# A change to a kernel

A Trainium2 kernel in raw Bass. Each change is traced through the code before it is run; then its result is given, and at the end why.

## The inputs

From the reference program:

~~~python
D_MODEL = 1024
BATCH = 1
SEQ = 512
DEPTH = 2
CHUNK = 64
Q_BLOCK = 128
CONV_K = 4
EPS = 1e-6
GLA_HEADS = 4
GLA_DK = 64
GLA_DV = 128
GLA_QK = GLA_HEADS * GLA_DK
GLA_WIDTH = GLA_HEADS * GLA_DV
GLA_GATE_RANK = 16
GLA_GATE_TEMP = 16.0
DIFF_HEADS = 4
DIFF_DH = 64
DIFF_DV = 2 * DIFF_DH
DIFF_QK = DIFF_HEADS * 2 * DIFF_DH
DIFF_WIDTH = DIFF_HEADS * DIFF_DV
MIX_WIDTH = GLA_WIDTH + DIFF_WIDTH
GLA_CONV_WIDTH = 2 * GLA_QK + GLA_WIDTH
SPLIT_SIZES = (GLA_QK, GLA_QK, GLA_WIDTH, GLA_GATE_RANK, GLA_WIDTH,
               DIFF_QK, DIFF_QK, DIFF_WIDTH, DIFF_WIDTH)
IN_WIDTH = 2 * GLA_QK + 2 * GLA_WIDTH + GLA_GATE_RANK + 2 * DIFF_QK + 2 * DIFF_WIDTH
DEPTH_2 = 1
CHUNK_2 = 128
A_WIDTH = D_MODEL
A_HEADS = 8
A_HEAD_DIM = A_WIDTH // A_HEADS
B_WIDTH = D_MODEL
B_GROUPS = 16
B_GROUP_DIM = B_WIDTH // B_GROUPS
CONV_WIDTH = 3
D_FF = ((8 * D_MODEL // 3 + 127) // 128) * 128
N_IN = 2 * A_WIDTH + 3 * B_WIDTH + 2 * D_MODEL
_drawn_inputs = setup_inputs
def setup_inputs(seed=0):
    out = dict(first_inputs(seed))
    for name, value in second_inputs(seed + 1).items():
        if name != "x":
            out[name + "_2"] = value
    return out
def setup_inputs(seed=0):
    import zlib
    import numpy as np
    out = dict(_drawn_inputs(seed))
    spreads = {}
    factors = {'norm_g': 7.128,
     'w_gk': 3.165,
     'b_gk': 8.0,
     'gla_norm_g': 8.0,
     'qn_g': 8.0,
     'kn_g': 8.0,
     'lam_q1': 5.909,
     'lam_k1': 4.574,
     'lam_q2': 4.798,
     'lam_k2': 6.183,
     'diff_norm_g': 8.0,
     'sgu_norm_2': 200.0,
     'sgu_b_2': 200.0,
     'ffn2_norm_2': 83.912,
     'ffn1_norm_2': 8.0,
     'ffn1_w_in_2': 2.867,
     'ffn1_w_out_2': 2.875,
     'mix_norm_2': 5.925}
    for name, (base, spread) in spreads.items():
        noise = np.random.default_rng([zlib.crc32(name.encode()), seed]).standard_normal(out[name].shape)
        drawn = base * np.exp(spread * noise) if base else spread * noise
        out[name] = __import__('jax').numpy.asarray(drawn.astype(out[name].dtype))
    for name, factor in factors.items():
        out[name] = (out[name] * factor).astype(out[name].dtype)
    return out
~~~

## The kernel

This version passes the check below. Parts that the changes do not touch are left out, as marked.

~~~python
import math
from contextlib import ExitStack
import numpy as np
import concourse.bass as bass
import concourse.mybir as mybir
F32 = mybir.dt.float32
F32R = mybir.dt.float32r
ALU = mybir.AluOpType
ACT = mybir.ActivationFunctionType
AX_X = mybir.AxisListType.X
P = 128
D = 1024
S = 512
KT = D // P
TB = S // P
EPS = 1e-6
LAYERS = 2
# ... lines 18 to 22 left out
CONV_K = 4
GLA_QK = 256
WIDTH = 512
D_FF = 2816
FT = D_FF // P
FH = FT // 2
CW = 16 * P
FW = FH * P
NEG = -1.0e30
L_CONV, L_Q, L_K, L_V, L_Z, L_OUT = 4, 2, 2, 2, 4, 4
L_UNITS = L_Q + L_K + L_V + L_CONV + L_Z + L_OUT
# ... lines 34 to 37 left out
UNIT0 = {"layer0": 0, "layer1": L_UNITS, "ffn1": 2 * L_UNITS}
# ... lines 39 to 44 left out
LATE_SETS = (((0, 2 * D, 2 * D + D), (1, 0, D)), ((1, D, 3 * D),))
ADA_LATE = len(LATE_SETS) * KT
LATE_BUFS = 3
ADA_COLS = 4
ADA_BLOCK = 256
def layer_order():
    parts = [("part", stage, j, p) for stage, n in
             (("conv", L_CONV), ("k", L_K), ("q", L_Q), ("v", L_V), ("z", L_Z))
             for j in range(n) for p in range(4)]
# ... lines 54 to 60 stand in the diff
        put(2 * m + 2, "conv", m)
    put(14, "conv_act", range(0, 4))
    put(19, "conv_act", range(4, KT))
    put(21, "k_sums", 0)
    put(21, "turn_k")
    for tb in range(TB):
        put(21 + tb, "turn_v", tb)
    put(25, "k_sums", 1)
# ... lines 69 to 93 left out
    put(53, "mix", 1)
    put(53, "diff_root")
    put(54, "mix", 2)
    put(54, "mix", 3)
    for tb in range(TB):
        put(55, "gated_r", 1, tb)
    for tb in range(TB):
        put(55, "gated_z", 1, tb)
    order = []
# ... lines 103 to 113 stand in the diff
PART0 = {"conv": 0, "k": L_CONV, "q": L_CONV + L_K, "v": L_CONV + L_K + L_Q,
         "z": L_CONV + L_Q + L_K + L_V}
def emptied(unit, t):
    return 2 * (unit // 2) + 3 + t
# ... lines 118 to 124 left out
def build(nc, ins, out):
    ctx = ExitStack()
    with ctx:
        def sem(name):
            return ctx.enter_context(nc.semaphore(name))
# ... lines 130 to 137 left out
        def sb(name, shape, dt=F32):
            n = (4 * int(np.prod(shape[1:])) + 31) // 32 * 32
            t = at(name, shape, dt, cursor[0])
            cursor[0] += n
            return t
        ps = ctx.enter_context(nc.psum_tensor("ps", [P, 8, 512], F32))
        x = sb("x", [P, KT, S])
        xh = sb("xh", [P, KT, S], F32R)
        xl = sb("xl", [P, KT, S], F32R)
        raw = [sb(f"raw{u}", [P, CW]) for u in range(2)]
        wh = [sb(f"wh{u}", [P, CW], F32R) for u in range(2)]
        wl = [sb(f"wl{u}", [P, CW], F32R) for u in range(2)]
        ones = sb("ones", [P, P])
        ident = sb("ident", [P, P])
        later = sb("later", [P, P])
# ... lines 153 to 158 stand in the diff
        sq = sb("sq", [P, 2, S])
        tmp = sb("tmp", [P, 2, S])
        diag = sq[:, 1].rearrange("p (b c) -> p b c", b=TB)
        norm_sd = sb("norm_sd", [P, TB])
        norm_r = sb("norm_r", [P, TB])
        mod = sb("mod", [P, LAYERS, 24])
        b_ada = sb("b_ada", [P, LAYERS, 24])
        norm_g = sb("norm_g", [P, LAYERS, KT])
        gains = sb("gains", [P, 4, KT])
# ... lines 168 to 181 left out
        c_wide = sb("c_wide", [P, KT, 32])
# ... lines 183 to 194 left out
        u_in = place("u_in", [P, KT, S + CONV_K - 1])
        at_conv = cursor[0]
        conv = place("conv", [P, KT, S])
# ... lines 198 to 259 left out
        raw_landed = [sem(f"raw_landed{u}") for u in range(2)]
# ... lines 261 to 264 left out
        tile_done = sem("tile_done")
        banks_free = [sem(f"banks_free{u}") for u in range(2)]
# ... lines 267 to 272 left out
        ada_landed = [sem(f"ada_landed{b}") for b in range(D // ADA_BLOCK)]
        late_landed = [sem(f"late_landed{n}") for n in range(LATE_BUFS)]
        late_used = sem("late_used")
        consts = sem("consts")
        dve_step = sem("dve_step")
        act_step = sem("act_step")
        pool_step = sem("pool_step")
        c_ready = sem("c_ready")
# ... lines 281 to 286 stand in the diff
        ada_read = sem("ada_read")
        lam_ready = sem("lam_ready")
        lam_exp = sem("lam_exp")
        x_ready = sem("x_ready")
        sq_ready = sem("sq_ready")
        sq_used = sem("sq_used")
        sumsq_ready = sem("sumsq_ready")
        norm_ss = sem("norm_ss")
        norm_root = sem("norm_root")
        diag_ready = sem("diag_ready")
        norm_bc = sem("norm_bc")
        tmp_ready = sem("tmp_ready")
        high_ready = sem("high_ready")
        low_ready = sem("low_ready")
# ... lines 301 to 358 left out
        sgu_free = sem("sgu_free")
        m_sig = sem("m_sig")
        m_sig_used = sem("m_sig_used")
        y_ready = sem("y_ready")
# ... lines 363 to 369 stand in the diff
        block = ctx.enter_context(nc.Block())
        segments = []
        for l in range(LAYERS):
            segments += [(ins[f"layer{l}_stream"], L_UNITS, CW)]
        segments += [(ins["ffn1_in_stream"], FT, CW), (ins["ffn1_out_stream"], 2 * KT, FW),
                     (ins["mixer_stream"], M_UNITS, CW),
                     (ins["ffn2_in_stream"], FT, CW), (ins["ffn2_out_stream"], 2 * KT, FW)]
        CHUNKS = sum(count for _, count, _ in segments)
# ... lines 378 to 384 left out
        def _(sp):
            sp.dma_start(c_col[:], ins["c_col"]).then_inc(c_in, 16)
            sp.dma_start(x[:], ins["x_t"]).then_inc(x_in, 16)
            for b in range(D // ADA_BLOCK):
# ... lines 389 to 393 left out
                if b in (0, 3):
                    u = b // 3
                    sp.dma_start(raw[u][:], ins["layer0_stream"][u]).then_inc(raw_landed[u], 16)
            def load_pair(dram, size, i, chunk):
                for u in range(2):
                    sp.wait_ge(half_split, i * 2 + (chunk + u - 1))
                    sp.wait_ge(w_ready, i * 2 + (chunk + u - 1))
                    sp.dma_start(raw[u][:, 0:size], dram[i * 2 + u]).then_inc(raw_landed[u], 16)
# ... lines 402 to 412 stand in the diff
            for k in range(KT):
                sp.wait_ge(y_ready, k + 1)
                sp.dma_start(out[:, k], y[:, k]).then_inc(y_out, 16)
            sp.wait_ge(y_out, 16 * KT)
        @block.gpsimd
        def _(pool):
            nc.gpsimd.memset(ones[:], 1.0).then_inc(pool_step, 1)
            nc.gpsimd.memset(ident[:], 0.0).then_inc(pool_step, 1)
            nc.gpsimd.memset(later[:], 1.0 / 16).then_inc(pool_step, 1)
            nc.gpsimd.memset(glr[:], 1.0).then_inc(pool_step, 1)
            nc.gpsimd.memset(c_wide[:], 0.0).then_inc(pool_step, 1)
# ... lines 424 to 428 left out
            def split(size, i, chunk, u):
                pool.wait_ge(w_high, i * 2 + (chunk + u + 1))
                for half in range(2):
                    cols = slice(half * size // 2, (half + 1) * size // 2)
                    last = nc.gpsimd.tensor_tensor(wl[u][:, cols], raw[u][:, cols], wh[u][:, cols].bitcast(F32),
                                                   ALU.subtract)
                    last.then_inc(half_split if half == 0 else w_ready, 1)
# ... lines 436 to 443 left out
        def _(act):
# ... lines 445 to 447 left out
            def small_loads(n):
                if n == 0:
                    for dst, src in small:
                        act.dma_start(dst[:], src).then_inc(small_in, 16)
# ... lines 452 to 461 left out
            def link(ins_):
                chain[0] += 1
                ins_.then_inc(act_step, 1)
                act.wait_ge(act_step, chain[0])
            def take_high(chunk, i=0):
                if isinstance(i, int) and chunk >= CHUNKS:
                    return
                u = chunk % 2
                act.wait_ge(raw_landed[u], i * 16 + (16 * (chunk // 2) + 16))
                nc.scalar.activation(wh[u][:], raw[u][:], ACT.Copy).then_inc(w_high, 1)
# ... lines 472 to 474 left out
            nc.scalar.activation(c_wide[:, :, 0], c_col[:], ACT.Silu).then_inc(c_ready, 1)
# ... lines 476 to 485 left out
            def squares(n, ms=range(KT)):
                for m in ms:
# ... lines 488 to 494 left out
                    nc.scalar.activation(sq[:, m % 2], x[:, m], ACT.Square).then_inc(sq_ready, 1)
            def raw_high(n, gain, m):
                act.wait_ge(x_ready, (n - 1) * KT + m + 1)
                nc.scalar.activation(xh[:, m], x[:, m], ACT.Copy, scale=gain[:, m:m + 1]
                                     ).then_inc(high_ready, 1)
            def output_squares(n, unit, chunk, count, gain=None):
                def both(m):
                    if gain is not None:
                        raw_high(n, gain, m)
                    squares(n, (m,))
                for j in range(count):
                    both(2 * j)
                    if j == count - 1:
                        both(2 * j + 1)
                    act.wait_ge(tile_done, 2 * (unit + j + 1))
                    if j < count - 1:
# ... lines 511 to 516 stand in the diff
                act.wait_ge(norm_ss, n + 1)
                nc.scalar.activation(norm_sd[:], ps[:, 6, 0:TB], ACT.Sqrt, bias=eps[:, 0:1],
                                     scale=1.0 / D).then_inc(norm_root, 1)
                if n == 0:
                    for b in range(D // ADA_BLOCK):
                        act.wait_ge(ada_rows, b + 1)
                        if b >= 2:
                            act.wait_ge(ada_cols, b - 1)
                        nc.scalar.activation(attn_t[:, b % 2], ps[:, 4 + b % 2], ACT.Copy).then_inc(rows_copied, 1)
                        if b == 0:
                            take_high(first)
                            small_loads(0)
                        if b == 3:
                            take_high(first + 1)
                        act.wait_ge(mod_ready, b + 1)
                        for k in (2 * b, 2 * b + 1):
                            act.wait_ge(xn_ready, k + 1)
                            nc.scalar.activation(xh[:, k], xn[:, k], ACT.Identity, bias=mod[:, 0, k:k + 1],
                                                 scale=mod[:, 0, 8 + k:9 + k]).then_inc(high_ready, 1)
                        if b == 1:
                            small_loads(1)
                    act.wait_ge(lam_ready, 1)
                    nc.scalar.activation(lam_e[:], lam_s[:], ACT.Exp).then_inc(lam_exp, 1)
                    return
                if splits:
# ... lines 542 to 547 stand in the diff
                nc.scalar.activation(dst, tmp[:, k % 2], ACT.Copy).then_inc(high_ready, 1)
            act.wait_ge(consts, N_CONST)
            mod_loads()
            squares(0)
            for l in range(LAYERS):
                unit0 = UNIT0[f"layer{l}"]
                norm(l)
                def empty(stage, j, t):
                    unit = unit0 + PART0[stage] + j
                    u = unit % 2
                    act.wait_ge(tile_done, 2 * unit + t + 1)
# ... lines 559 to 561 left out
                    bank = ps[:, t]
                    func = ACT.Silu if last else ACT.Copy
                    if stage == "conv":
                        dst = u_in[:, 2 * j + t, CONV_K - 1:]
                    elif stage == "q":
                        dst = q[:, 2 * j + t]
                    else:
                        dst = {"k": k_tok, "v": v, "z": zg}[stage][:, 2 * t:2 * t + 2, 256 * j:256 * j + 256]
                        bank = bank.rearrange("p (b c) -> p b c", b=2)
                    nc.scalar.activation(dst, bank, func).then_inc(banks_free[u], 1)
                    if t and last:
                        take_high(unit + 2)
                def mix_highs(j):
                    g, tb = j // TB, j % TB
                    act.wait_ge(o_turned, l * 8 + j + 1)
                    nc.scalar.activation(mix_h[g][:, :, tb * P:tb * P + P],
                                         ps[:, mix_bank(j)].rearrange("p (h c) -> p h c", h=4),
                                         ACT.Copy, scale=o_g[:, l, g:g + 1]).then_inc(mix_high, 1)
                def exps(s):
# ... lines 581 to 585 left out
                    for m, dst in enumerate((prob[:, s % 2, 0:n], ps[:, b + 1, 0:n])):
                        nc.scalar.activation(dst, ps[:, b + m, 0:n], ACT.Exp,
                                             bias=nbias[:, s % 2, m:m + 1],
                                             scale=r_qk[:, 1, qb, 2 * h + m:2 * h + m + 1],
                                             accum_out=zs[:, s % 2, m:m + 1]).then_inc(exp_done, 1)
                def copy_turned(s):
# ... lines 592 to 595 left out
                    nc.scalar.activation(attn_t[:, s % 2, 0:n], ps[:, 6, 0:n], ACT.Copy
                                         ).then_inc(at_copied, 1)
                def copy_o(s):
                    qb, h, _ = step(s)
                    act.wait_ge(pv_done, l * STEPS + s + 1)
                    nc.scalar.activation(o_diff[:, qb, h * P:h * P + P], ps[:, 7, 0:P],
# ... lines 602 to 608 stand in the diff
                        nc.scalar.activation(glr[0:2 * RANK], ps[0:2 * RANK, 4], ACT.Copy).then_inc(glr_copied, 1)
                        if l == 0:
                            for n in range(2):
                                late_load(n)
# ... lines 613 to 615 left out
                    elif stage == "ada_rows":
                        if l == 0:
# ... lines 618 to 620 left out
                            nc.scalar.activation(sumsq[:], ps[:, 2], ACT.Copy).then_inc(late_rows, 1)
                    elif stage == "conv_act":
                        for m in at_[0]:
                            act.wait_ge(conv_done, l * KT + m + 1)
                            nc.scalar.activation(conv[:, m], conv[:, m], ACT.Silu).then_inc(conv_act, 1)
                    elif stage == "gate":
# ... lines 627 to 630 left out
                        nc.scalar.activation(soft[:], soft[:], ACT.Ln, bias=eps[:, 2:3]).then_inc(gate_soft, 1)
# ... lines 632 to 638 left out
                    elif stage == "turn_v":
                        tb = at_[0]
                        act.wait_ge(gv_turned, l * TB + tb + 1)
                        nc.scalar.activation(gv[:, tb], ps[:, 4 + tb % 2], ACT.Copy).then_inc(gv_ready, 1)
                    elif stage == "read_out":
                        tb = at_[0]
                        act.wait_ge(gla_o, l * TB + tb + 1)
                        nc.scalar.activation(o_gla[:, tb].rearrange("p (a b c) -> p a b c", a=2, b=2),
                                             ps[:, 6:8, 0:256].rearrange("p b (a c) -> p a b c", a=2),
                                             ACT.Copy).then_inc(gla_copied, 1)
# ... lines 649 to 652 left out
                    elif stage == "q_sums":
                        act.wait_ge(q_rows, l + 1)
                        nc.scalar.activation(sumsq[:], ps[:, 5], ACT.Copy).then_inc(q_copied, 1)
                    elif stage == "q_norm":
                        act.wait_ge(q_ss, l + 1)
                        nc.scalar.activation(r_qk[:, 1].rearrange("p b (h m) -> p b h m", m=2),
                                             ps[:, 4].rearrange("p (b h r) -> p b h r", b=TB, h=HEADS)[:, :, :, 0:2],
                                             ACT.Sqrt, bias=eps[:, 0:1], scale=1.0 / DK).then_inc(q_root, 1)
                        act.wait_ge(o_var, 2 * l + 1)
                        nc.scalar.activation(sd_o[:, 0], ss_o[:, 0], ACT.Sqrt, bias=eps[:, 1:2],
                                             scale=1.0 / P).then_inc(o_root, 1)
                    elif stage == "turn_keys":
                        for h in at_[0]:
                            act.wait_ge(k_turned, l * HEADS + h + 1)
                            nc.scalar.activation(kf[:, h], ps[:, 2 + h % 2], ACT.Copy).then_inc(kf_ready, 1)
# ... lines 668 to 677 left out
                    elif stage == "z_act":
                        if at_[0] == 0:
                            for j in range(2):
                                act.wait_ge(banks_free[j], emptied(unit0 + PART0["z"] + j, 1))
                            gates = zg[:, :, 0:WIDTH]
                        else:
                            act.wait_ge(banks_free[0], emptied(unit0 + PART0["z"] + 2, 1))
                            gates = zg[:, :, WIDTH:WIDTH + 256]
                        nc.scalar.activation(gates, gates, ACT.Silu).then_inc(z_act, 1)
                    elif stage == "diff_root":
                        nc.scalar.activation(spare[:, 0:1], eps[:, 0:1], ACT.Sqrt)
                        act.wait_ge(o_var, 2 * l + 2)
                        nc.scalar.activation(sd_o[:, 1], ss_o[:, 1], ACT.Sqrt, bias=eps[:, 0:1],
                                             scale=1.0 / P).then_inc(o_root, 1)
                        nc.scalar.activation(spare[:, 1:2], eps[:, 0:1], ACT.Silu)
# ... lines 693 to 699 stand in the diff
                    act.wait_ge(norm_bc, n + 1)
                    nc.scalar.activation(r_bc[:], ps[:, 7], ACT.Copy).then_inc(r_copied, 1)
                unit, chunk = UNIT0[name], CHUNK0[name]
                split = SPLIT0[name]
                gate0 = 0 if name == "ffn1" else FT
                with act.Fori(0, FT // 2) as i:
                    for u in range(2):
# ... lines 707 to 709 left out
                        else:
                            act.wait_ge(tile_done, i * 4 + (2 * unit + 2 * u + 1))
                            act.wait_ge(tmp_ready, i * 2 + (split + u - 1))
                            nc.scalar.activation(gate[:, u], ps[:, 2 * u], ACT.Silu).then_inc(ff_gate, 1)
                        act.wait_ge(tile_done, i * 4 + (2 * unit + 2 * u + 2))
                        take_high(chunk + 2 + u, i)
                        act.wait_ge(tmp_ready, i * 2 + (split + u + 1))
                        nc.scalar.activation(fh[:, bass.ds(i * 2 + u, 1)], tmp[:, u:u + 1], ACT.Copy
                                             ).then_inc(high_ready, 1)
                unit += FT
                chunk += FT
                for m in range(KT):
                    act.wait_ge(half_used, (0 if name == "ffn1" else KT) + m + 1)
                    take_high(chunk + 2 * m + 2)
                    if m < KT - 1:
                        act.wait_ge(tile_done, 2 * (unit + m + 1))
# ... lines 726 to 729 left out
                    if m == KT - 1:
                        act.wait_ge(tile_done, 2 * (unit + m + 1))
# ... lines 732 to 804 left out
        def _(pe):
            def products(bank_ap, wt, xk, first, last):
                (w0, w1), (x0, x1) = wt, xk
                nc.tensor.matmul(bank_ap, w0, x0, start=first, stop=False)
                nc.tensor.matmul(bank_ap, w0, x1, start=False, stop=False)
                return nc.tensor.matmul(bank_ap, w1, x0, start=False, stop=last)
            def claim(i, unit, u):
                pe.wait_ge(banks_free[u], i * 2 + (unit + 2))
            def half_ready(i, chunk, u, half):
                pe.wait_ge(w_ready if half else half_split, i * 2 + (chunk + u + 1))
            def chunk_ready(i, chunk, u):
                for half in range(2):
                    half_ready(i, chunk, u, half)
# ... lines 818 to 822 left out
            def feature_tile(u, t, moving):
                for k in range(KT):
                    cols = slice((t * KT + k) * P, (t * KT + k + 1) * P)
                    last = products(ps[:, 2 * u + t], (wh[u][:, cols], wl[u][:, cols]),
                                    (moving[0][:, k], moving[1][:, k]), k == 0, k == KT - 1)
                last.then_inc(tile_done, 1)
            def token_block(u, tb, bank):
                cols = slice(tb * P, tb * P + P)
                dst = ps[:, bank + tb // 2, (tb % 2) * 256:(tb % 2) * 256 + 256]
                for k in range(KT):
                    w = slice(k * 256, k * 256 + 256)
                    nc.tensor.matmul(dst, xh[:, k, cols], wh[u][:, w], start=(k == 0), stop=False)
                    nc.tensor.matmul(dst, xl[:, k, cols], wh[u][:, w], start=False, stop=False)
                    last = nc.tensor.matmul(dst, xh[:, k, cols], wl[u][:, w], start=False,
                                            stop=(k == KT - 1))
                return last
            def token_unit(i, unit, chunk, u):
                claim(i, unit, u)
                chunk_ready(i, chunk, u)
                for tb in range(TB):
# ... lines 843 to 857 stand in the diff
                first_steps(moving, low0, range(KT // 2))
                if sums_of is not None:
                    norm_sums(sums_of)
                first_steps(moving, low0, range(KT // 2, KT))
            def first_token_unit(unit, chunk, u, low0=None, sums_of=None):
                claim(0, unit - u, u)
                chunk_ready(0, chunk - u, u)
                for k in range(KT):
                    if sums_of is not None and k == KT // 2:
                        norm_sums(sums_of)
                    if low0 is not None:
                        pe.wait_ge(low_ready, low0 + k + 1)
                    w = slice(k * 256, k * 256 + 256)
                    for tb in range(TB):
                        cols = slice(tb * P, tb * P + P)
                        dst = ps[:, 2 * u + tb // 2, (tb % 2) * 256:(tb % 2) * 256 + 256]
# ... lines 874 to 878 left out
                        if low0 is not None and k == KT - 1 and tb % 2:
                            last.then_inc(tile_done, 1)
                    if low0 is None:
                        last.then_inc(v_used, 1)
                if low0 is None:
                    pe.wait_ge(v_used, KT)
                    pe.sem_inc(tile_done, 2)
# ... lines 886 to 898 left out
            def ada_turn(b):
# ... lines 900 to 906 left out
            def late_tile(n):
                k, buf, half = n % KT, n % LATE_BUFS, n // KT
                loads = [len(LATE_SETS[i // KT]) for i in range(n + 1) if i % LATE_BUFS == buf]
                pe.wait_ge(late_landed[buf], 16 * sum(loads))
                if k == 0 and half:
                    pe.wait_ge(late_rows, half)
# ... lines 913 to 917 left out
            def norm_sums(n):
                pe.wait_ge(sumsq_ready, n + 1)
                for tb in range(TB):
                    nc.tensor.matmul(ps[:, 6, tb:tb + 1], sumsq[:, tb * P:tb * P + P], ones[:, 0:1],
                                     start=(tb == 0), stop=False)
                pe.wait_ge(sq_ready, (n + 1) * KT)
                for tb in range(TB):
                    last = nc.tensor.matmul(ps[:, 6, tb:tb + 1], sq[:, 1, tb * P:tb * P + P], ones[:, 0:1],
                                            start=False, stop=(tb == TB - 1))
                last.then_inc(norm_ss, 1)
            def norm_spread(n):
                pe.wait_ge(diag_ready, n + 1)
                nc.tensor.matmul(ps[:, 7], ones[:], sq[:, 1], start=True,
                                 stop=True).then_inc(norm_bc, 1)
            def norm(n):
                norm_sums(n)
                norm_spread(n)
            pe.wait_ge(consts, N_CONST)
            for l in range(LAYERS):
                unit0 = UNIT0[f"layer{l}"]
                if l == 0:
# ... lines 939 to 942 left out
                    norm_spread(0)
                    ada_block(1)
                    ada_turn(1)
                    claim(0, unit0, 0)
                    chunk_ready(0, unit0, 0)
                    first_steps((xh, xl), SPLIT0["norm0"], range(0, 2))
                    for b in (2, 3):
                        ada_block(b)
# ... lines 951 to 964 stand in the diff
                    if stage in ("conv", "q"):
                        if half == 0:
                            half_ready(0, unit, 0, t)
                        for k in range(half * KT // 2, (half + 1) * KT // 2):
                            cols = slice((t * KT + k) * P, (t * KT + k + 1) * P)
                            last = products(ps[:, t], (wh[u][:, cols], wl[u][:, cols]),
                                            (xh[:, k], xl[:, k]), k == 0, k == KT - 1)
# ... lines 972 to 975 left out
                    if half:
                        last.then_inc(tile_done, 1)
                out_unit = unit0 + L_UNITS - L_OUT
# ... lines 979 to 985 left out
                def first_out(u, t, ks):
                    for k in ks:
                        cols = slice((t * KT + k) * P, (t * KT + k + 1) * P)
# ... lines 989 to 991 left out
                    if ks[-1] == KT - 1:
                        last.then_inc(tile_done, 1)
# ... lines 994 to 1051 left out
                for stage, *at_ in ORDER:
# ... lines 1053 to 1057 left out
                    elif stage == "ada_turn":
                        if l == 0:
                            pe.wait_ge(late_rows, at_[0] + 1)
                            if at_[0]:
                                pe.wait_ge(late_mod, at_[0])
                            for i in range(TB):
                                last = nc.tensor.transpose(ps[:, 3, i * P:i * P + P], sumsq[:, i * P:i * P + P],
                                                           ident[:])
# ... lines 1066 to 1071 stand in the diff
                        last.then_inc(glr_done, 1)
                        if l == 0:
                            pe.wait_ge(small_in, N_SMALL)
                            nc.tensor.transpose(ps[:, 5, 0:2 * LAYERS], o_rows[:], ident[0:2 * LAYERS, 0:2 * LAYERS]
                                                ).then_inc(og_turned, 1)
# ... lines 1077 to 1096 left out
                    elif stage == "turn_k":
                        pe.wait_ge(conv_act, l * KT + 4)
                        pe.wait_ge(decay_exp, 2 * l + 2)
                        for tb in range(TB):
                            for p in range(2):
                                c0 = (tb % 2) * 256 + p * P
# ... lines 1103 to 1185 left out
            def ffn(name, n, late):
# ... lines 1187 to 1199 left out
                def output_tile(i, m, low0=None):
                    claim(i, unit, m)
                    for half in range(2):
                        pe.wait_ge(half_split, i * 4 + (chunk + 2 * m + half + 1))
                        pe.wait_ge(w_ready, i * 4 + (chunk + 2 * m + half + 1))
                        for kk in range(FH):
# ... lines 1206 to 1208 left out
                            cols = slice(kk * P, kk * P + P)
# ... lines 1210 to 1270 left out
        def _(dve):
            chain = [0]
            def link(ins_):
                chain[0] = chain[0] + 1
                ins_.then_inc(dve_step, 1)
                dve.wait_ge(dve_step, chain[0])
            def low(name, k, dst, hi):
                at_ = SPLIT0[name] + k
                dve.wait_ge(high_ready, at_ + 1)
                nc.vector.tensor_tensor(dst, tmp[:, k % 2], hi.bitcast(F32), ALU.subtract).then_inc(low_ready, 1)
            def tmp_free(name, k):
                at_ = SPLIT0[name] + k
                if at_ >= 2:
                    dve.wait_ge(low_ready, at_ - 1)
# ... lines 1285 to 1303 left out
            def norm(n, gain, shift=None):
                if n:
                    norm_head(n)
                dve.wait_ge(norm_bc, n + 1)
                for k in range(KT):
                    name = f"norm{n}"
                    if n == 5:
                        nc.vector.scalar_tensor_tensor(out=y[:, k], in0=x[:, k], scalar=gain[:, k:k + 1],
                                                       in1=ps[:, 7], op0=ALU.mult, op1=ALU.mult
                                                       ).then_inc(y_ready, 1)
                        continue
                    tmp_free(name, k)
                    if shift is None:
                        nc.vector.scalar_tensor_tensor(out=tmp[:, k % 2], in0=x[:, k],
                                                       scalar=gain[:, k:k + 1], in1=ps[:, 7],
                                                       op0=ALU.mult, op1=ALU.mult).then_inc(tmp_ready, 1)
                    else:
                        link(nc.vector.tensor_tensor(tmp[:, k % 2], x[:, k], ps[:, 7], ALU.mult))
                        nc.vector.tensor_scalar(tmp[:, k % 2], tmp[:, k % 2], gain[:, k:k + 1],
                                                shift[:, k:k + 1], ALU.mult, ALU.add).then_inc(tmp_ready, 1)
                    if k:
                        low(name, k - 1, xl[:, k - 1], xh[:, k - 1])
                if n < 5:
                    low(f"norm{n}", KT - 1, xl[:, KT - 1], xh[:, KT - 1])
            def raw_done(name):
                for k in range(KT):
                    dve.wait_ge(low_ready, SPLIT0[name] + k + 1)
                    dve.sem_inc(tmp_ready, 1)
# ... lines 1332 to 1375 left out
            def scale_gain(l, ks=(0, KT - 1)):
                k0, k1 = ks[0], ks[1] + 1
                scale = mod[:, l, 8 + k0:8 + k1]
# ... lines 1379 to 1389 left out
            def conv_zeros():
                link(nc.vector.memset(u_in[:, :, 0:CONV_K - 1], 0.0))
# ... lines 1392 to 1394 left out
            def first_low(k):
                dve.wait_ge(high_ready, k + 1)
# ... lines 1397 to 1402 left out
            dve.wait_ge(norm_bc, 1)
            dve.wait_ge(mod_in, 32)
            for b in range(D // ADA_BLOCK):
                ks = (2 * b, 2 * b + 1)
# ... lines 1407 to 1415 left out
                dve.sem_inc(mod_ready, 1)
                dve.wait_ge(xn_ready, 2 * b + 2)
                for k in ks:
                    if k >= 2:
                        dve.wait_ge(low_ready, k - 1)
                    nc.vector.tensor_scalar(tmp[:, k % 2], xn[:, k], mod[:, 0, 8 + k:9 + k], mod[:, 0, k:k + 1],
                                            ALU.mult, ALU.add).then_inc(tmp_ready, 1)
                for k in ks:
                    dve.wait_ge(tmp_ready, k + 1)
# ... lines 1425 to 1427 left out
            nc.vector.tensor_tensor(qkg[:], qk_g[:, :, 0], qk_g[:, :, 1], ALU.mult).then_inc(dve_step, 1)
            nc.vector.tensor_tensor(lam_p[:], lam_in[:, :, 0:4:2], lam_in[:, :, 1:4:2], ALU.mult
                                    ).then_inc(dve_step, 1)
            chain[0] += 2
            dve.wait_ge(dve_step, chain[0])
# ... lines 1433 to 1443 stand in the diff
                        link(nc.vector.scalar_tensor_tensor(out=neglam[:, ll:ll + 1], in0=lam_e[:, ll, 1:2],
                                                            scalar=-lam_init(ll), in1=lam_e[:, ll, 0:1],
                                                            op0=ALU.add, op1=ALU.subtract))
                def copied(stage, j, t=1):
                    unit = unit0 + PART0[stage] + j
                    dve.wait_ge(banks_free[unit % 2], emptied(unit, t))
                def head_sums(g, tb):
                    o_sq = conv[:, 2 + tb % 2]
# ... lines 1452 to 1472 left out
                def combine(s):
# ... lines 1474 to 1478 left out
                    nc.vector.scalar_tensor_tensor(out=prob[:, s % 2, 0:n], in0=ps[:, 3 + 2 * (s % 2), 0:n],
                                                   scalar=share[:, s % 2], in1=prob[:, s % 2, 0:n],
                                                   op0=ALU.mult, op1=ALU.add).then_inc(attn_ready, 1)
# ... lines 1482 to 1489 left out
                for stage, *at_ in ORDER:
                    if stage == "ada_turn":
                        if l == 0:
                            dve.wait_ge(late_cols, at_[0] + 1)
                            if at_[0] == 0:
                                modulation(0, slice(16, 24), ada_columns(3)[:, 0:2])
                                modulation(1, slice(0, 8), ada_columns(3)[:, 2:4])
# ... lines 1497 to 1502 stand in the diff
                            dve.wait_ge(og_turned, 1)
                            link(nc.vector.tensor_copy(o_g[:].rearrange("p l a -> p (l a)"), ps[:, 5, 0:2 * LAYERS]))
                            for ll in range(LAYERS):
                                link(nc.vector.tensor_scalar(o_g[:, ll, 1:2], o_g[:, ll, 1:2], 1.0 - lam_init(ll),
                                                             None, ALU.mult))
                            dve.sem_inc(og_ready, 1)
                    elif stage == "conv":
# ... lines 1510 to 1551 left out
                    elif stage == "q_squares":
# ... lines 1553 to 1557 left out
                        half = q[:, at_[0][0]:at_[0][1] + 1]
                        nc.vector.tensor_scalar(half, half, qkg[:, l:l + 1], None, ALU.mult).then_inc(q_scaled, 1)
                    elif stage == "k_sums":
# ... lines 1561 to 1566 left out
                        if j:
                            dve.sem_inc(k_var, 1)
# ... lines 1569 to 1587 left out
                    elif stage == "diff_ss":
# ... lines 1589 to 1591 left out
                        if qb == 0:
                            dve.sem_inc(o_var, 1)
# ... lines 1594 to 1602 left out
                        mix_lows(at_[0])
                for j in range(TB, 2 * TB):
                    mix_lows(j)
                if l + 1 < LAYERS:
# ... lines 1607 to 1613 stand in the diff
                    dve.wait_ge(r_copied, 1 if name == "ffn1" else 2)
                else:
                    norm(n, gain)
                unit, split = UNIT0[name], SPLIT0[name]
                gate0 = 0 if name == "ffn1" else FT
                with dve.Fori(0, FT // 2) as i:
                    for u in range(2):
                        if late:
                            dve.wait_ge(tile_done, i * 4 + (2 * unit + 2 * u + 1))
                            dve.wait_ge(tmp_ready, i * 2 + (split + u - 1))
# ... lines 1624 to 1626 left out
                        dve.wait_ge(tile_done, i * 4 + (2 * unit + 2 * u + 2))
                        dve.wait_ge(low_ready, i * 2 + (split + u - 1))
                        nc.vector.tensor_tensor(tmp[:, u], ps[:, 2 * u + 1], gate[:, u], ALU.mult
                                                ).then_inc(tmp_ready, 1)
                        dve.wait_ge(tmp_ready, i * 2 + (split + u + 1))
                        dve.sem_inc(banks_free[u], 2)
                        dve.wait_ge(high_ready, i * 2 + (split + u + 1))
# ... lines 1634 to 1639 left out
            dve.wait_ge(norm_bc, 4)
            for k in range(KT):
                tmp_free("norm3b", k)
                nc.vector.scalar_tensor_tensor(out=tmp[:, k % 2], in0=x[:, k], scalar=gains[:, 1, k:k + 1],
                                               in1=ps[:, 7], op0=ALU.mult, op1=ALU.mult).then_inc(tmp_ready, 1)
# ... lines 1645 to 1651 left out
            dve.sem_inc(m_prod, 2)
# ... lines 1653 to 1716 left out
    both = np.stack([_tiles(a).reshape(P, KT, n, P), _tiles(b).reshape(P, KT, n, P)])
# ... lines 1718 to 1731 left out
def kernel(x, c, w_ada, b_ada, norm_g, w_in, conv_w, w_gk, b_gk, gla_norm_g, qn_g, kn_g, lam_q1, lam_k1,
# ... lines 1733 to 1755 left out
    at, cols = 0, {}
    for name, n in (("gq", 256), ("gk", 256), ("gv", 512), ("lr", RANK), ("gz", 512), ("dq", 512),
                    ("dk", 512), ("dv", 512), ("dz", 512)):
        cols[name] = slice(at, at + n)
# ... lines 1760 to 1782 left out
~~~

## The check

Each version is built for the chip and then run in the instruction-level simulator with its race detector on. The run must end, and the outputs must be finite and agree with the reference within bounds. A version can fail by a data race, a semaphore race, a deadlock, NaN or inf, wrong values, a read of memory that it has not written, or a refusal by the build. The simulator fills memory that was never written with NaN and refuses most reads of bytes that still belong to an earlier tile.

## Change 1, to the kernel above

~~~diff
--- before.py
+++ after.py
@@ -54,7 +54,7 @@
     after = {}
     def put(n, *stage):
         after.setdefault(n, []).append(stage)
-    put(3, "lr")
+    put(4, "lr")
     put(6, "gate")
     put(10, "decay")
     for m in range(KT):
@@ -103,11 +103,11 @@
     for n, part in enumerate(parts):
         order.append(part)
         for piece in range(ADA_LATE):
-            if n == 4 + piece * 8 // 5:
+            if n == 5 + piece * 8 // 5:
                 order.append(("ada", piece))
                 if piece % KT == KT - 1:
                     order.append(("ada_rows", piece // KT))
-        order += [("ada_turn", half) for half in range(2) if n == (17, 30)[half]]
+        order += [("ada_turn", half) for half in range(2) if n == (18, 31)[half]]
         order += after.get(n, [])
     return order
 ORDER = layer_order()
@@ -153,6 +153,7 @@
         inchunk = sb("inchunk", [P, 2])
         inhalf = sb("inhalf", [P, 32])
         eps = sb("eps", [P, 3])
+        shift_sums = sb("shift_sums", [P, 2])
         ada_sums = sb("ada_sums", [P, 4])
         spare = sb("spare", [P, 2])
         sumsq = sb("sumsq", [P, S])
@@ -281,6 +282,13 @@
         late_rows = sem("late_rows")
         late_cols = sem("late_cols")
         late_mod = sem("late_mod")
+        unit_used = sem("unit_used")
+        shift_rows = sem("shift_rows")
+        shift_copied = sem("shift_copied")
+        shift_cols = sem("shift_cols")
+        spread_copied = sem("spread_copied")
+        unit_scaled = sem("unit_scaled")
+        unit_moved = sem("unit_moved")
         ada_rows = sem("ada_rows")
         rows_copied = sem("rows_copied")
         ada_cols = sem("ada_cols")
@@ -363,7 +371,7 @@
         y_out = sem("y_out")
         SPLIT0 = {}
         n = 0
-        for name, count in (("norm0", 8), ("norm1", 8), ("norm2", 8), ("ffn1", FT), ("norm3", 8), ("norm3b", 8),
+        for name, count in (("norm0", 8), ("norm1", 8), ("norm1b", 8), ("norm2", 8), ("ffn1", FT), ("norm3", 8), ("norm3b", 8),
                             ("sgb", 2 * 8), ("merge", 8), ("norm4", 8), ("ffn2", FT)):
             SPLIT0[name] = n
             n += count
@@ -402,11 +410,13 @@
             chunk = 2
             for n, (dram, count, size) in enumerate(segments):
                 if n < LAYERS:
-                    runs = ((0 if n else 2, L_CONV), (L_CONV + L_Q, L_CONV + L_Q + L_K), (L_CONV, L_CONV + L_Q),
+                    runs = ((0, 2), (2, L_CONV))[1 - n:] + ( (L_CONV + L_Q, L_CONV + L_Q + L_K), (L_CONV, L_CONV + L_Q),
                             (L_CONV + L_Q + L_K, L_UNITS))
                 else:
                     runs = ((0, count),)
                 for c0, c1 in runs:
+                    if n == 1 and c0 == 2:
+                        sp.wait_ge(shift_rows, 1)
                     with sp.Fori(0, (c1 - c0) // 2) as i:
                         load_pair(dram[c0:c1], size, i, chunk)
                     chunk += c1 - c0
@@ -511,6 +521,8 @@
                         take_high(chunk + j + 2)
                         both(2 * j + 1)
             def norm(n, splits=True):
+                if n == 1:
+                    return first_unit_moved()
                 first = (0, CHUNK0["layer1"], CHUNK0["ffn1"], CHUNK0["mixer"], CHUNK0["ffn2"], CHUNKS)[n]
                 if not splits:
                     take_high(first + 1)
@@ -542,6 +554,32 @@
                     take_high(first + 1)
                     for k in range(KT):
                         high(f"norm{n}", k, xh[:, k])
+            def first_unit_moved():
+                unit = UNIT0["layer1"]
+                take_high(unit + 1)
+                nc.scalar.activation(spare[:, 0:1], eps[:, 0:1], ACT.Sqrt)
+                act.wait_ge(norm_ss, 2)
+                nc.scalar.activation(norm_sd[:], ps[:, 6, 0:TB], ACT.Sqrt, bias=eps[:, 0:1],
+                                     scale=1.0 / D).then_inc(norm_root, 1)
+                act.wait_ge(shift_rows, 1)
+                nc.scalar.activation(sq[:, 0, 0:256], ps[:, 2, 0:256], ACT.Copy).then_inc(shift_copied, 1)
+                act.wait_ge(norm_bc, 2)
+                nc.scalar.activation(sumsq[:], ps[:, 7], ACT.Copy).then_inc(spread_copied, 1)
+                for k in range(KT):
+                    if k == 2:
+                        for t in range(2):
+                            act.wait_ge(unit_scaled, t + 1)
+                            dst = u_in[:, t, CONV_K - 1:]
+                            nc.scalar.activation(dst, dst, ACT.Identity, bias=shift_sums[:, t:t + 1]
+                                                 ).then_inc(banks_free[0], 1)
+                    if k == 4:
+                        act.wait_ge(tile_done, 2 * unit + 2)
+                        take_high(unit + 2)
+                    act.wait_ge(tmp_ready, SPLIT0["norm1b"] + k + 1)
+                    link(nc.scalar.activation(tmp[:, k % 2], tmp[:, k % 2], ACT.Identity, bias=mod[:, 1, k:k + 1],
+                                              scale=mod[:, 1, 8 + k:9 + k]))
+                    act.wait_ge(unit_used, k + 1)
+                    nc.scalar.activation(xh[:, k], tmp[:, k % 2], ACT.Copy).then_inc(high_ready, 1)
             def high(name, k, dst):
                 at_ = SPLIT0[name] + k
                 act.wait_ge(tmp_ready, at_ + 1)
@@ -602,7 +640,7 @@
                                          ACT.Copy, scale=rz[:, s % TB, 0:1]).then_inc(o_copied, 1)
                 for stage, *at_ in ORDER:
                     if stage == "part":
-                        if at_[2] % 2:
+                        if at_[2] % 2 and not (l and at_[0:2] == ["conv", 0]):
                             empty(at_[0], at_[1], at_[2] // 2)
                     elif stage == "lr":
                         act.wait_ge(glr_done, l + 1)
@@ -693,7 +731,9 @@
                 for j in range(TB, 2 * TB):
                     mix_highs(j)
                 out_unit = unit0 + L_UNITS - L_OUT
-                output_squares(l + 1, out_unit, out_unit, L_OUT, gains[:, 0] if l == LAYERS - 1 else None)
+                if l == 0:
+                    act.wait_ge(late_mod, 2)
+                output_squares(l + 1, out_unit, out_unit, L_OUT, gains[:, 0] if l else mod[:, 1, 8:16])
             def ffn(name, n, late, next_gain=None):
                 norm(n, splits=not late)
                 if late:
@@ -843,15 +883,43 @@
                     last = token_block(u, tb, 2 * u)
                     if tb % 2:
                         last.then_inc(tile_done, 1)
-            def first_steps(moving, low0, ks):
+            def first_steps(moving, low0, ks, u=0, bank=0, used=None):
                 for k in ks:
                     pe.wait_ge(low_ready, low0 + k + 1)
                     for t in range(2):
                         cols = slice((t * KT + k) * P, (t * KT + k + 1) * P)
-                        last = products(ps[:, t], (wh[0][:, cols], wl[0][:, cols]),
+                        last = products(ps[:, bank + t], (wh[u][:, cols], wl[u][:, cols]),
                                         (moving[0][:, k], moving[1][:, k]), k == 0, k == KT - 1)
-                        if k == KT - 1:
+                        if used is None and k == KT - 1:
                             last.then_inc(tile_done, 1)
+                    if used is not None:
+                        last.then_inc(used, 1)
+            def first_moved_unit():
+                unit = UNIT0["layer1"]
+                claim(0, unit, 1)
+                chunk_ready(0, unit, 0)
+                raw_first = (xh, xl), SPLIT0["norm1"]
+                first_steps(*raw_first, range(0, 3), 0, 4, unit_used)
+                norm_sums(1)
+                first_steps(*raw_first, range(3, 4), 0, 4, unit_used)
+                pe.wait_ge(raw_landed[0], 16 * (unit // 2 + 1))
+                pe.wait_ge(late_mod, 2)
+                weights = raw[0][:].rearrange("p (t k c) -> p k t c", t=2, k=KT)
+                for r in range(KT // ADA_COLS):
+                    for g in range(ADA_COLS):
+                        k = r * ADA_COLS + g
+                        last = nc.tensor.matmul(ps[32 * g:32 * g + 32, 2, 0:256], c_wide[:, k], weights[:, k],
+                                                start=(r == 0), stop=(r == KT // ADA_COLS - 1))
+                last.then_inc(shift_rows, 1)
+                first_steps(*raw_first, range(4, 6), 0, 4, unit_used)
+                norm_spread(1)
+                pe.wait_ge(shift_copied, 1)
+                for t in range(2):
+                    last = nc.tensor.transpose(ps[:, 3, t * P:t * P + P], sq[:, 0, t * P:t * P + P], ident[:])
+                last.then_inc(shift_cols, 1)
+                first_steps(*raw_first, range(6, KT), 0, 4, unit_used)
+                pe.wait_ge(unit_used, KT)
+                pe.sem_inc(tile_done, 2)
             def first_feature_unit(unit, chunk, moving, low0, sums_of=None):
                 claim(0, unit, 0)
                 chunk_ready(0, chunk, 0)
@@ -951,14 +1019,18 @@
                         ada_turn(b)
                         first_steps((xh, xl), SPLIT0["norm0"], range(2 * b - 2, 2 * b))
                     first_steps((xh, xl), SPLIT0["norm0"], range(KT - 2, KT))
-                else:
-                    norm(l)
                 def part(stage, j, p):
                     unit = unit0 + PART0[stage] + j
                     u, t, half = unit % 2, p // 2, p % 2
                     if (stage, j) == ("conv", 0):
                         if p == 0 and l:
-                            first_feature_unit(unit0, unit0, (xh, xl), SPLIT0[f"norm{l}"])
+                            first_moved_unit()
+                        return
+                    if l and (stage, j) == ("conv", 1):
+                        if p == 0:
+                            chunk_ready(0, unit, 0)
+                            claim(0, unit0, 0)
+                            first_steps((xh, xl), SPLIT0["norm1b"], range(KT), 1)
                         return
                     if half == 0:
                         pe.wait_ge(banks_free[(unit - 1) % 2], emptied(unit - 1, t))
@@ -1066,6 +1138,7 @@
                             last.then_inc(late_cols, 1)
                     elif stage == "lr":
                         pe.wait_ge(lr_w, l + 1)
+                        pe.wait_ge(banks_free[unit0 % 2], emptied(unit0, 1))
                         for k in range(KT):
                             nc.tensor.matmul(ps[:, 4], wr[:, k], xh[:, k], start=(k == 0), stop=False)
                             last = nc.tensor.matmul(ps[:, 4], wr[:, k], xl[:, k], start=False, stop=(k == KT - 1))
@@ -1433,11 +1506,29 @@
             rank_weights(0)
             link(nc.vector.tensor_scalar(qkg[:], qkg[:], DK ** -0.5, None, ALU.mult))
             nc.vector.tensor_reduce(lam_s[:], lam_p[:], AX_X, ALU.add).then_inc(lam_ready, 1)
+            def first_unit_moved():
+                name, unit = "norm1b", UNIT0["layer1"]
+                raw_done("norm1")
+                dve.wait_ge(shift_cols, 1)
+                link(nc.vector.tensor_reduce(shift_sums[:], ps[:, 3, 0:256].rearrange("p (t g r) -> p t g r", t=2, g=4)
+                                             [:, :, :, 0], AX_X, ALU.add))
+                dve.wait_ge(spread_copied, 1)
+                for k in range(KT):
+                    if k == 2:
+                        dve.wait_ge(tile_done, 2 * unit + 2)
+                        for t in range(2):
+                            nc.vector.tensor_tensor(u_in[:, t, CONV_K - 1:], ps[:, 4 + t], sumsq[:], ALU.mult
+                                                    ).then_inc(unit_scaled, 1)
+                    tmp_free(name, k)
+                    nc.vector.tensor_tensor(tmp[:, k % 2], x[:, k], ps[:, 7], ALU.mult).then_inc(tmp_ready, 1)
+                    if k:
+                        low(name, k - 1, xl[:, k - 1], xh[:, k - 1])
+                low(name, KT - 1, xl[:, KT - 1], xh[:, KT - 1])
             for l in range(LAYERS):
                 unit0 = UNIT0[f"layer{l}"]
+                conv_zeros()
                 if l:
-                    norm(l, mod[:, l, 8:16], mod[:, l, 0:8])
-                conv_zeros()
+                    first_unit_moved()
                 if l == 0:
                     dve.wait_ge(lam_exp, 1)
                     for ll in range(LAYERS):
@@ -1497,6 +1588,7 @@
                             else:
                                 modulation(1, slice(8, 24), ada_columns(3))
                                 scale_gain(1)
+                                link(nc.vector.tensor_copy(c_wide[:, :, 0], mod[:, 1, 0:8]))
                             dve.sem_inc(late_mod, 1)
                     elif stage == "lr":
                         if l == 0:
@@ -1607,7 +1699,7 @@
                     rank_zeros()
                     rank_weights(l + 1)
                 residual(l + 1, unit0 + L_UNITS - L_OUT, lambda m: mod[:, l, 16 + m:17 + m], False,
-                         gain=gains[:, 0] if l == LAYERS - 1 else None)
+                         gain=gains[:, 0] if l else mod[:, 1, 8:16])
             def ffn(name, n, gain, late=False, next_gain=None):
                 if late:
                     raw_done(f"norm{n}")
~~~

### Trace

1. The diff, hunk by hunk.
- `layer_order`: `lr` moves from part 3 to 4; ada pieces and turns move one later.
- `sb`: `shift_sums` [P, 2] is added.
- Semaphores: seven new names.
- `SPLIT0`: `norm1b` (8) sits between `norm1` and `norm2`.
- SP: layer 1's first run is cut in (0,2) and (2,4), with a wait on `shift_rows` between.
- ACT: `norm(1)` becomes `first_unit_moved`; the (conv,0) empties are skipped in layer 1; `output_squares` gets a gain in layer 0.
- PE: `first_steps` gains u, bank and used; `first_moved_unit` is new (banks 2 to 7); (conv,1) of layer 1 gets its own path; `lr` gets a wait.
- DVE: `first_unit_moved`, an earlier `conv_zeros`, a copy to `c_wide`, and a gain for `residual`.

2. Split counters. `norm0` is 0, `norm1` 8, `norm1b` 16, `norm2` 24. `raw_high` adds 8 to `high_ready` for norm1, and the lows add 8 to `low_ready`. `raw_done("norm1")` brings `tmp_ready` to 16. The loop then adds 8 to each of the three. ACT waits `tmp_ready` at 17..24 and DVE's `low` waits `high_ready` at 17..24. Every later name moves by 8 through `SPLIT0`, so the counts agree.

3. SP and `raw[0]`. The layer 0 slice `[1 - n:]` gives (2,4); layer 1 gives both runs. Layer 1 unit 18 is chunk 18, the tenth load of `raw[0]`, so `16 * (unit // 2 + 1)` = 160 is exact. PE reads `raw[0]` directly for the shift product. Can chunk 20 overwrite it? Its load comes after `sp.wait_ge(shift_rows, 1)`, and that increment rides the last shift matmul; matmuls complete in order. Chunk 19 lies in the earlier run and does not need `shift_rows`.

4. High parts of weights. `output_squares` with chunk 14 takes 16, 17, 18; `first_unit_moved` takes 19, after unit 17's `tile_done` wait. Chunk 20 is taken at k == 4 after `tile_done` 38, which PE sets with `pe.sem_inc(tile_done, 2)` once `unit_used` is 8. So wh[0] is no longer read.

5. PSUM banks. `claim(0, unit, 1)` waits `banks_free[1]` >= 20, equal to `emptied(17, 1)`, so banks 2 and 3 of unit 17 are free. The moved unit accumulates in banks 4 and 5. Their attention readers precede the mix values that unit 14 consumed, so they are finished. Does (conv,1) with default bank 0 disagree with its reader? `empty` reads `bank = ps[:, t]` for every unit, and ordinary parts write `ps[:, t]`; banks 0 and 1 are right, and `claim(0, unit0, 0)` covers unit 16. Its `tile_done` reaches 39 and 40, as ACT waits.

`lr` writes bank 4. DVE reads banks 4 and 5 before `unit_scaled`; ACT then raises `banks_free[0]` from 20 to 22; `lr` waits `emptied(18, 1)` = 22. In layer 0 it waits 4, met at part 3, before `lr` in ACT's order.

6. Bank 7. PE's spread raises `norm_bc` to 2; ACT copies bank 7 to `sumsq`; DVE waits `spread_copied` before its own read of bank 7. The two readers therefore never overlap, which matters because the Trainium skill's PSUM page counts two readers in one bank and quadrant as a collision. Bank 2 is read by ACT after `shift_rows`, and bank 3 by DVE after `shift_cols`.

7. Who makes `diag_ready` reach 2, now that DVE no longer calls `norm(1)`? The late `ffn` does only `raw_done`, then waits `r_copied`, which needs a spread. The head for a raw norm must thus sit in `residual` with a gain or in the left-out lines after `raw_done`. Both are called for norm1 now. The deciding lines are left out; the printed use supports it.

8. Deadlock walk. PE: steps 0..2 need `low_ready` 9..11, then `norm_sums(1)` gives `norm_ss` 2. ACT makes `norm_root`; DVE makes the diagonal. PE does step 3, the shift product, steps 4 and 5, then the spread. ACT copies bank 2 into `sq[:, 0]`, and PE transposes. PE's steps 6 and 7 need only raw lows, so `tile_done` 38 arrives without the loop. DVE at k = 0, 1 makes tmp; `low` 0 needs ACT's k = 0, which needs `unit_used` 1. At k = 2 DVE waits 38, issues both scalings, then tmp; ACT's k = 2 waits for those. The middle trip k = 4 needs chunk 20, already released by `shift_rows`. The last is k = 7, with its low after the loop. No cycle appears.

9. Overwrites. xh[k] is replaced after `unit_used` >= k+1, and xl[k] after that through `high_ready`. tmp is changed in place under `link`, and DVE's subtraction follows `high_ready`. `sq[:, 0]` was read for the sums before `sumsq_ready`, which PE awaited before `norm_ss`. `sumsq` was read by PE before `norm_ss` 2, so ACT may refill it.

10. Values. Raw xh+xl is x·gain; times W, times r, plus the shift row times W equals the former normalised product. `c_wide` column 0 is the layer 1 shift, copied after `late_cols` 2, so all late products are over; the other 31 columns are zero from the memset. Each group g writes its own 32 partitions of bank 2, all 128 filled. After the transposes, columns 0, 32, 64, 96 hold the four partial sums, and the reduce over g yields one number per feature in `shift_sums[:, t]`. The weight view `p k t c` matches `(t * KT + k) * P`. The moving operand is [P, 2, 128] against a [32, 256] output: equal counts, 256 of 512 columns, one bank.

11. `late_mod` 2 precedes ACT's first use of `mod[:, 1, 8:16]`, and DVE made it itself. `unit_scaled` follows the linked reduce, so ACT's bias is ready.

12. Order shift. Piece 7 lands at 16 with its turn at 18; piece 15 at 29 with its turn at 31. Could `q_sums` refill `sumsq` before the turn? q ends at part 31, and at 31 the turn is appended before the other stages. Placement of `turn_keys`, which uses banks 2 and 3, is in left-out lines; it stays open.

13. `conv_zeros` now comes right after `residual(1)`, whose waits cover every output unit; its columns 0..2 do not meet the new `u_in` writes at 3 onward.

14. Weighing. No printed line gives a fault. The riskiest new access is PE's read of `raw[0]`, closed by `sp.wait_ge(shift_rows, 1)`. Remaining doubt lies in the unseen `residual`, the unseen stage order and the shape check on the three-dimensional moving operand. The forecast is a pass.

Verdict before the run: it passes the check (chance of passing: 77 in 100).

### Result

The version passed the check. It also gave the right result on a Trainium2 chip.

## Why change 1 passed

A near version failed with a data race:

~~~text
PsumBankConflict: PSUM bank conflict (core 0): DVE READ(ps) and the earlier Activation READ(ps) both use PSUM bank 7, partitions 0-31, and nothing orders them: the earlier instruction is Activation instruction #239 and engine DVE is only synchronized with Activation instructions through #238.
Prior Instruction I-1126 : ACT Activation wait:S[norm_bc]>=2 out=[dt.float32@sumsq_67_set:[[512, 128], [1, 512]]] in=[dt.float32@ps_set+3584:[[4096, 128], [1, 512]], 0, 1, 0] func=ActivationFunctionType.Copy  update:S[spread_copied]++1
[cut]
~~~

From that version to this one:

~~~diff
--- before.py
+++ after.py
@@ -1513,9 +1513,8 @@
                 link(nc.vector.tensor_reduce(shift_sums[:], ps[:, 3, 0:256].rearrange("p (t g r) -> p t g r", t=2, g=4)
                                              [:, :, :, 0], AX_X, ALU.add))
-                dve.wait_ge(norm_bc, 2)
+                dve.wait_ge(spread_copied, 1)
                 for k in range(KT):
                     if k == 2:
                         dve.wait_ge(tile_done, 2 * unit + 2)
-                        dve.wait_ge(spread_copied, 1)
                         for t in range(2):
                             nc.vector.tensor_tensor(u_in[:, t, CONV_K - 1:], ps[:, 4 + t], sumsq[:], ALU.mult
~~~

PSUM bank 7 was the weakest place. After `norm_spread(1)` two engines read it: ACT with `nc.scalar.activation(sumsq[:], ps[:, 7], ACT.Copy)`, and DVE with `tensor_tensor(tmp[:, k % 2], x[:, k], ps[:, 7], ALU.mult)`. Both become ready at `norm_bc` 2.

In the near version DVE waited for bank 7 only with `dve.wait_ge(norm_bc, 2)` before its loop and took `spread_copied` at `k == 2`, so its reads for k = 0 and 1 were unordered with the ACT copy. The message names that pair: a DVE READ of bank 7 against the earlier Activation instruction #239, I-1126, which waits `S[norm_bc]>=2` and updates `S[spread_copied]`.

Here `dve.wait_ge(spread_copied, 1)` stands before the loop. The increment rides on the ACT copy itself, so every DVE read of bank 7 follows it. It also implies `norm_bc` 2, and still orders `sumsq` before the scalings at k = 2.

The rule, that two engines may not access one bank and quadrant at once, reads included, stands in the message and in the Trainium skill's PSUM page, which measured ScalarE-read with VectorE-read colliding on trn2. The near version on a chip: not run.

The trace in hindsight. Step 6 decided it: it paired the two readers of bank 7 and closed them with `spread_copied`. 

Step 7 rested on left-out lines for `diag_ready`, and step 12 left the place of `turn_keys` open. Step 5's claim about earlier attention readers of banks 4 and 5 and step 13's about the waits in `residual` also lean on left-out lines. The pass on the simulator and the right result on the chip settle these doubts for this version, as well as step 14's doubt about the three-dimensional moving operand.

To carry over: when a change lets a second engine read a PSUM bank and quadrant, check that the two engines' reads are ordered, as here by one engine's first read waiting on a semaphore raised by the other engine's read, since a shared wait on the producer leaves the two reads unordered.
